# A change to a kernel

A Trainium2 kernel in Tile. Each change is traced through the code before it is run; then its result is given, and at the end why.

## The inputs

From the reference program:

~~~python
D_MODEL = 1024
BATCH = 1
SEQ = 512
DEPTH = 1
GDN_HEADS = 8
GDN_DK = 128
GDN_DV = 128
GDN_CONV = 4
GDN_CHUNK = 64
DIL_PATTERN = ((128, 1), (512, 4), (2048, 16))
DIL_HEADS_PER_GROUP = 4
DIL_HD = 128
DIL_BLOCK = 128
N_EXPERTS = 64
TOP_K = 8
N_GROUPS = 8
TOPK_GROUPS = 4
D_EXPERT = 256
D_SHARED = 256
ROUTE_SCALE = 2.5
MOE_TOKEN_BLOCK = 512
EPS = 1e-6
GDN_QK_W = GDN_HEADS * GDN_DK
GDN_V_W = GDN_HEADS * GDN_DV
N_DIL_GROUPS = len(DIL_PATTERN)
DIL_HEADS = N_DIL_GROUPS * DIL_HEADS_PER_GROUP
DIL_W = DIL_HEADS * DIL_HD
DIL_OUT_W = DIL_HEADS_PER_GROUP * DIL_HD
SPLIT_WIDTHS = (GDN_QK_W, GDN_QK_W, GDN_V_W, GDN_V_W, GDN_HEADS, GDN_HEADS,
                DIL_W, DIL_W, DIL_W, D_MODEL, D_MODEL)
IN_W = sum(SPLIT_WIDTHS)
SPLIT_OFFSETS = tuple(sum(SPLIT_WIDTHS[:i + 1]) for i in range(len(SPLIT_WIDTHS) - 1))
kernel_name = "hybrid_gdn_dilated_moe_adaln"
_drawn_inputs = setup_inputs
def setup_inputs(seed: int = 0) -> dict:
    key = jax.random.key(seed)
    ks = jax.random.split(key, 24)
    L, D, E = DEPTH, D_MODEL, N_EXPERTS
    nrm = lambda k, shape, scale: jax.random.normal(k, shape, jnp.float32) * scale
    dt = jnp.exp(jax.random.uniform(ks[7], (L, GDN_HEADS), jnp.float32, math.log(1e-3), math.log(1e-1)))
    return {
        "x": nrm(ks[0], (BATCH, SEQ, D), 1.0),
        "c": nrm(ks[1], (BATCH, D), 1.0),
        "w_ada": nrm(ks[2], (L, D, 6 * D), 0.5 * D ** -0.5),
        "b_ada": nrm(ks[3], (L, 6 * D), 0.02),
        "g_mix": 1.0 + nrm(ks[4], (L, D), 0.05),
        "w_in": nrm(ks[5], (L, D, IN_W), D ** -0.5),
        "gdn_conv_w": nrm(ks[6], (L, GDN_CONV, 2 * GDN_QK_W + GDN_V_W), 0.5),
        "gdn_a_log": jnp.log(jax.random.uniform(ks[8], (L, GDN_HEADS), jnp.float32, 1.0, 16.0)),
        "gdn_dt_bias": dt + jnp.log(-jnp.expm1(-dt)),
        "gdn_norm_g": 1.0 + nrm(ks[9], (L, GDN_DV), 0.05),
        "dil_q_norm_g": 1.0 + nrm(ks[10], (L, DIL_HD), 0.05),
        "dil_k_norm_g": 1.0 + nrm(ks[11], (L, DIL_HD), 0.05),
        "w_up_gdn": nrm(ks[12], (L, GDN_V_W, D), GDN_V_W ** -0.5),
        "w_up_dil": nrm(ks[13], (L, DIL_OUT_W, D), DIL_OUT_W ** -0.5),
        "w_out": nrm(ks[14], (L, D, D), D ** -0.5),
        "g_ffn": 1.0 + nrm(ks[15], (L, D), 0.05),
        "w_router": nrm(ks[16], (L, D, E), D ** -0.5),
        "router_bias": nrm(ks[17], (L, E), 0.01),
        "w_exp_gate": nrm(ks[18], (L, E, D, D_EXPERT), D ** -0.5),
        "w_exp_up": nrm(ks[19], (L, E, D, D_EXPERT), D ** -0.5),
        "w_exp_down": nrm(ks[20], (L, E, D_EXPERT, D), D_EXPERT ** -0.5),
        "w_sh_gate": nrm(ks[21], (L, D, D_SHARED), D ** -0.5),
        "w_sh_up": nrm(ks[22], (L, D, D_SHARED), D ** -0.5),
        "w_sh_down": nrm(ks[23], (L, D_SHARED, D), D_SHARED ** -0.5),
    }
def setup_inputs(seed=0):
    import zlib
    import numpy as np
    out = dict(_drawn_inputs(seed))
    spreads = {}
    factors = {'gdn_norm_g': 3.615, 'dil_q_norm_g': 8.0, 'dil_k_norm_g': 7.662}
    for name, (base, spread) in spreads.items():
        noise = np.random.default_rng([zlib.crc32(name.encode()), seed]).standard_normal(out[name].shape)
        drawn = base * np.exp(spread * noise) if base else spread * noise
        out[name] = __import__('jax').numpy.asarray(drawn.astype(out[name].dtype))
    for name, factor in factors.items():
        out[name] = (out[name] * factor).astype(out[name].dtype)
    return out
~~~

## The kernel

This version passes the check below. Parts that the changes do not touch are left out, as marked.

~~~python
from contextlib import ExitStack
import concourse.bass as bass
import concourse.tile as tile
from concourse import mybir
from concourse._compat import with_exitstack
from concourse.masks import make_identity
F32 = mybir.dt.float32
F32R = mybir.dt.float32r
BF16 = mybir.dt.bfloat16
I32 = mybir.dt.int32
AF = mybir.ActivationFunctionType
ALU = mybir.AluOpType
# ... lines 13 to 15 left out
P = 128
T = 512
D = 1024
KD = D // P
NT = T // P
# ... lines 21 to 24 left out
E = 64
NS = 4
NPAIR = (E - NS) // 2
NQ = NPAIR + NS
DOUBLE = 6
NJ = 31
# ... lines 31 to 35 left out
        self.tiles = tiles
        self.turn = {tag: 0 for tag in tiles}
    def tile(self, shape, dt, name=None, tag=None, bufs=None):
        ts = self.tiles[tag]
        self.turn[tag] += 1
        return ts[(self.turn[tag] - 1) % len(ts)]
def take(pool, specs):
    tiles = {}
    for tag, (shape, dt, bufs) in specs.items():
        tiles[tag] = []
        for _ in range(bufs):
            t = pool.tile(shape, dt, name="fx", tag=tag, bufs=bufs)
            tiles[tag].append(t)
    return Fixed(tiles)
class Builder:
    def __init__(self, ctx, tc, A, out, dbg=None, stop=None):
        self.ctx, self.tc, self.nc = ctx, tc, tc.nc
        self.A, self.out, self.dbg, self.stop = A, out, dbg or {}, stop
        self.const = ctx.enter_context(tc.tile_pool(name="const", bufs=1))
        self.ring = ctx.enter_context(tc.tile_pool(name="ring", bufs=2))
        self.dram = ctx.enter_context(tc.tile_pool(name="scratch", bufs=1, space=DRAM))
        self.psum = ctx.enter_context(tc.tile_pool(name="psum", bufs=2, space=PSUM))
    def ps_mm(self):
        t = self.psum.tile([P, 512], F32, name="ps_mm", tag="mm", bufs=3)
        return t
    def ps_tp(self):
        t = self.psum.tile([P, 512], F32, name="ps_tp", tag="tp", bufs=2)
        return t
# ... lines 64 to 69 left out
    def raw4(self):
        t = self.ring.tile([P, 1024], F32, name="raw4", tag="raw4", bufs=4)
        return t
    def split8(self, src, kd, n, pool_half=False):
        nc = self.nc
        hi = self.ring.tile([P, 2048], F32R, name="hi8", tag="hi8", bufs=2)
        lo = self.ring.tile([P, 2048], F32R, name="lo8", tag="lo8", bufs=2)
# ... lines 77 to 88 left out
        src = self.A["w_in"][0].rearrange("(k p) f -> p k f", p=P)[:, :, c0 : c0 + 256]
# ... lines 90 to 117 left out
        A = self.A
        cc = c.tile([P, KD], F32, name="cc")
        nc.scalar.dma_start(cc, A["c"][0].rearrange("(p k) -> p k", k=KD))
        th = c.tile([P, KD], F32, name="cth")
        nc.scalar.activation(th, cc, AF.Tanh, scale=0.5)
        nc.vector.scalar_tensor_tensor(th, th, 1.0, cc, op0=ALU.add, op1=ALU.mult)
# ... lines 124 to 135 left out
        ps = self.ps_tp()
# ... lines 137 to 148 left out
        src = self.A["w_ada"][0].rearrange("(p k) f -> p k f", k=KD)
# ... lines 150 to 158 left out
        acc = self.ring.tile([P, 256], F32, name="acc", tag="acc", bufs=2)
# ... lines 160 to 171 left out
                row = self.ring.tile([1, 256], F32, name="row", tag="row", bufs=2)
# ... lines 173 to 181 left out
    def ada_rows(self, b):
        nc = self.nc
        idx, bb = 2 + b // 4, b % 4
        acc = self.ada_block(idx * D + bb * 256)
        def done():
# ... lines 187 to 192 left out
            row = self.ring.tile([1, 256], F32, name="row", tag="row", bufs=2)
# ... lines 194 to 196 left out
    def input_stage(self, pool):
        nc, A = self.nc, self.A
# ... lines 199 to 217 left out
        def adar():
            if turn[0] % 4 == 1:
                two.append(pool.tile([P, 2048], F32, name="adar", tag="ekq", bufs=2))
# ... lines 221 to 223 left out
        turn = [0]
# ... lines 225 to 237 left out
        for k in range(KD):
            xk = xnT[k // 4][:, k % 4, :]
            eng = nc.gpsimd if k % 3 == 2 else nc.vector
# ... lines 241 to 244 left out
    def gdn_gates(self, pool):
        nc, A = self.nc, self.A
# ... lines 247 to 252 left out
        ps = self.ps_mm()
# ... lines 254 to 276 left out
        nc.scalar.activation(e, e, AF.Exp, scale=-1.0)
# ... lines 278 to 313 left out
    def conv_silu(self, pool, ps, col, out):
# ... lines 315 to 320 left out
        th = pool.tile([P, T], F32, name="cth2", tag="cth2", bufs=1)
        nc.scalar.activation(th, y, AF.Tanh)
        nc.vector.scalar_tensor_tensor(out, th, 1.0, y, op0=ALU.add, op1=ALU.mult)
# ... lines 324 to 342 left out
    def gdn_keys(self, pool):
# ... lines 344 to 349 left out
        for pair in range(4):
            kdec = pool.tile([P, HALF * NT, P], F32, name="kdec", tag="kdec", bufs=4)
            self.kdec.append(kdec)
            for j, pt in self.gdn_project(pool, "k", 2 * pair, lambda j: self.k_of(2 * pair + j)):
# ... lines 354 to 356 left out
                wd = pool.tile([P, NT], F32, name="wd", tag="wd", bufs=3)
# ... lines 358 to 401 left out
        nc.scalar.activation(gb, gb, AF.Exp, scale=-1.0)
        nc.gpsimd.tensor_tensor(gb, gb, self.incl[:, None, :].to_broadcast([P, NT, P]), op=ALU.mult)
        ps = self.ps_tp()
# ... lines 405 to 523 left out
    def gdn(self, dq0):
        nc, tc = self.nc, self.tc
        with tc.tile_pool(name="gdn", bufs=1, side="right", reuse_waits="tile") as pool:
# ... lines 527 to 562 left out
    def dil_project(self, pq, g, pr):
        nc = self.nc
        res, later = [], []
# ... lines 566 to 576 left out
        def turn(kind, dst, i2, qn):
            pt = self.ps_tp()
            for x in range(4):
                self.transpose(pt[:, x * P : (x + 1) * P], qn[:, x, :])
            ov = dst.rearrange("p h (i t) -> p i h t", t=P)[:, i2 * 2 : i2 * 2 + 2]
            iv = pt.rearrange("p (i h t) -> p i h t", i=2, h=2)
            if kind == "q":
                nc.scalar.mul(ov, iv, self.gqk)
            else:
                nc.scalar.copy(ov, iv)
# ... lines 587 to 609 left out
    def dil_attend(self, pool, g, pr, qT, kT, vv):
# ... lines 611 to 614 left out
        for i2 in range(2 if g else NT):
# ... lines 616 to 627 left out
            else:
                xs = slice(i2 * 2, i2 * 2 + 2)
                lo = P if i2 == 0 else 0
# ... lines 631 to 675 left out
        nc.gpsimd.iota(r4, pattern=[[0, 4], [1, 32]], base=0, channel_multiplier=0)
        nc.gpsimd.iota(rp, pattern=[[0, 4], [0, 32]], base=0, channel_multiplier=1)
# ... lines 678 to 708 left out
    def dil_exchange(self, pool, pr, gs):
# ... lines 710 to 712 left out
        for g in gs:
            sd = self.dram.tile([T, 2, 2], F32, name="sd%d%d" % (g, pr))
            src, dst = (inorder, strided) if g == 0 else (strided, inorder)
# ... lines 716 to 719 left out
    def dil_mix(self, pool, pr):
# ... lines 721 to 724 left out
        for hf in range(2):
            xs = slice(4 * hf, 4 * hf + 4)
            eng = nc.vector if hf else nc.gpsimd
# ... lines 728 to 736 left out
        hi = self.opool.tile([P, 2, T], F32R, name="ybh", tag="o4", bufs=4)
        lo = self.opool.tile([P, 2, T], F32R, name="ybl", tag="o4", bufs=4)
# ... lines 739 to 753 left out
        self.yaT = [ypool.tile([P, H, T], F32R, name="yaT%d" % s, tag="y16", bufs=2) for s in range(2)]
# ... lines 755 to 762 left out
    def dilated(self, ypool, dq0):
# ... lines 764 to 767 left out
        with tc.tile_pool(name="dil", bufs=1, side="right", reuse_waits="tile") as pool:
# ... lines 769 to 786 left out
    def merge(self, pool):
# ... lines 788 to 790 left out
        A = self.A
# ... lines 792 to 795 left out
        for m2 in range(4):
# ... lines 797 to 815 left out
            for j in range(2):
# ... lines 817 to 820 left out
                hi, lo = [mT[s][m // 4][:, m % 4, :] for s in range(2)]
# ... lines 822 to 824 left out
    def meta_constants(self, late):
        nc, c = self.nc, self.meta
        A = self.A
# ... lines 828 to 845 left out
        nc.gpsimd.iota(io, pattern=[[1, P]], base=0, channel_multiplier=0)
        self.iota = c.tile([P, P], F32, name="iota")
        nc.vector.tensor_copy(self.iota, io)
        self.iota1 = c.tile([P, P], BF16, name="iota1")
        nc.vector.tensor_scalar_add(self.iota1, self.iota, 1.0)
        self.rows = c.tile([P, NT], I32, name="rows")
        nc.gpsimd.iota(self.rows, pattern=[[P, NT]], base=0, channel_multiplier=1)
# ... lines 853 to 858 left out
        self.iota2 = c.tile([P, P], BF16, name="iota2")
        nc.vector.tensor_scalar_add(self.iota2, self.iota1, float(P))
        self.rv = self.opool.tile([P, NT, NQ, 9], BF16, name="rv", tag="o4", bufs=4)
# ... lines 862 to 874 left out
        self.posm, self.posx = [tb[:, 256 + x : 256 + x + NT * NQ].rearrange("p (i q) -> p i q", q=NQ)
                                for x in (0, NT * NQ)]
        self.sp3 = tb[:, 528 : 528 + NT * 2 * NPAIR].rearrange("p (i s q) -> p i s q", i=NT, s=2)
        self.wab = tb[:, 768 : 768 + NT * 2 * NPAIR].rearrange("p (i s q) -> p i s q", i=NT, s=2)
        self.thr = tb[:, 528 : 528 + NT * E].rearrange("p (i e) -> p i e", e=E)
# ... lines 880 to 889 left out
        self.idx = c.tile([P, NQ + DOUBLE], I32, name="idx")
        self.cmb = c.tile([P, NQ + DOUBLE, 2], F32, name="cmb")
# ... lines 892 to 894 left out
    def route(self, a, b):
        nc, n = self.nc, b - a
        th = self.thr[:, a:b]
        sel4 = self.ring.tile([P, NT, E], F32, name="r_sel", tag="row", bufs=2)
        g8 = self.ring.tile([P, NT, 8, 8], F32, name="r_g8", tag="row", bufs=2)
        sel = sel4[:, 0:n]
# ... lines 901 to 905 left out
        gs, mg, m8, sm = [self.rsm[:, x, 0:n] for x in range(4)]
# ... lines 907 to 918 left out
        for i in range(n):
            nc.vector.max(out=m8[:, i], in_=sel[:, i])
            nc.vector.match_replace(out=rep[:, i], in_to_replace=m8[:, i], in_values=sel[:, i],
                                    imm_value=-2.0 * BIG)
        mask = self.maskb[:, a:b]
        nc.vector.tensor_tensor(mask, rep[:, 0:n], sel, op=ALU.not_equal)
        for i in range(a, b):
            nc.vector.tensor_tensor(self.pre[:, i + 1, :], self.pre[:, i, :], self.maskb[:, i, :], op=ALU.add)
        nc.vector.tensor_scalar(th, th, 1.0, 1e-30, op0=ALU.add, op1=ALU.max)
        for i in range(n):
# ... lines 929 to 935 stand in the diff
        nc = self.nc
        nc.vector.tensor_copy(dst[0], src)
        nc.vector.tensor_tensor(r, src, dst[0], op=ALU.subtract)
# ... lines 939 to 941 left out
    def positions(self):
        nc = self.nc
        self.split3([self.rv[:, :, NPAIR:NQ, 3 + x] for x in range(3)], self.comb[:, :, 0:NS],
                    self.sp3[:, :, 0, 0:NS])
        ps = self.ps_tp()
        o = ps[:, 0 : NT * NS].rearrange("p (i q) -> p i q", q=NS)
        nc.tensor.matmul(o, self.strict, self.maskb[:, :, 0:NS], start=True, stop=False)
# ... lines 949 to 951 left out
    def pair_experts(self):
        nc, c = self.nc, self.meta
        pc = self.ps_tp()
        nc.tensor.matmul(pc[0:E, 0:1], self.pre[:, NT, :], self.onesb[:, 0:1], start=True, stop=True)
        nc.tensor.matmul(pc[0:E, 1 : 1 + E], self.onesb[:, 0:E], self.pre[:, NT, :], start=True, stop=True)
        kc, kr = self.keyc, self.keyr
        nc.vector.scalar_tensor_tensor(kc, pc[0:E, 0:1], 64.0, kc, op0=ALU.mult, op1=ALU.add)
        nc.vector.scalar_tensor_tensor(kr, pc[0:E, 1 : 1 + E], 64.0, kr, op0=ALU.mult, op1=ALU.add)
        rank = c.tile([E, 1], F32, name="rank")
        nc.vector.scalar_tensor_tensor(kr, kr, kc, self.ones[0:E, 0:E], op0=ALU.is_gt, op1=ALU.mult, accum_out=rank)
        self.perm = c.tile([E, 2 * NPAIR], F32, name="perm")
        nc.vector.tensor_scalar(self.perm, self.ranks, rank, None, op0=ALU.is_equal)
        pi = self.ps_tp()
        nc.tensor.matmul(pi[0:1, 0 : 2 * NPAIR], self.ipf[0:E], self.perm, start=True, stop=True)
        self.wi = c.tile([1, 2 * NPAIR], I32, name="wi")
        nc.vector.tensor_copy(self.wi, pi[0:1, 0 : 2 * NPAIR])
    def pair_weights(self):
        nc, c = self.nc, self.meta
        ct = self.dq0.tile([P, T], F32, name="ct", tag="qn", bufs=1)[0:E].rearrange("e (i t) -> e i t", t=P)
        pt = self.ps_tp()
        for i in range(NT):
            self.transpose(pt[0:E, i * P : (i + 1) * P], self.comb[:, i, :])
        nc.scalar.copy(ct, pt[0:E].rearrange("e (i t) -> e i t", t=P))
        n2 = 2 * NPAIR
        pw = self.ps_tp()
        for i in range(NT):
            nc.tensor.matmul(pw[:, i * n2 : (i + 1) * n2], ct[:, i, :], self.perm, start=True, stop=True)
        w4 = pw[:, 0 : NT * n2].rearrange("p (i s q) -> p i s q", i=NT, s=2)
        nc.scalar.copy(self.wab, w4)
        mk = self.mk = c.tile([P, NT, 2, NPAIR], BF16, name="mk")
        nc.vector.tensor_single_scalar(mk, w4, 0.0, op=ALU.not_equal)
        nc.vector.tensor_tensor(mk[:, :, 0], mk[:, :, 0], mk[:, :, 1], op=ALU.is_gt)
    def pair_rows(self):
        nc, c, mk = self.nc, self.meta, self.mk
        n2 = 2 * NPAIR
        pre = self.pre2
        for i in range(NT):
            nc.vector.tensor_tensor(pre[:, i + 1], pre[:, i], mk[:, i], op=ALU.add)
        po = self.ps_tp()
        o = po[:, 0 : NT * n2]
        o4 = o.rearrange("p (i s q) -> p i s q", i=NT, s=2)
        flat = lambda x: x.rearrange("p i s q -> p (i s q)")
        nc.tensor.matmul(o, self.strict, flat(mk), start=True, stop=False)
        nc.tensor.matmul(o, self.onesb, flat(pre[:, 0:NT]), start=False, stop=True)
        cnt = po[:, NT * n2 : NT * n2 + n2]
        nc.tensor.matmul(cnt, self.onesb, pre[:, NT].rearrange("p s q -> p (s q)"), start=True, stop=True)
        u = self.sp3
        nc.vector.scalar_tensor_tensor(u, o4, 1.0, mk, op0=ALU.add, op1=ALU.mult)
        pos = self.posm[:, :, 0:NPAIR]
        cb = cnt[:, NPAIR:n2]
        nc.vector.tensor_tensor(pos, mk[:, :, 0], cb[:, None, :].to_broadcast([P, NT, NPAIR]), op=ALU.mult)
        nc.vector.tensor_tensor(pos, pos, u[:, :, 0], op=ALU.add)
        nc.vector.tensor_tensor(pos, pos, u[:, :, 1], op=ALU.add)
        rw = self.rv[:, :, 0:NPAIR, 3:9].rearrange("p i q (s x) -> p i s q x", x=3)
        for s in range(2):
            self.split3([rw[:, :, s, :, x] for x in range(3)], self.wab[:, :, s], u[:, :, s])
        self.two = c.tile([P, DOUBLE], F32, name="two")
# ... lines 1009 to 1018 stand in the diff
            nc.sync.dma_start(raw, src[:, s])
            nc.scalar.copy(hi[:, s], raw)
            nc.vector.tensor_sub(lo[:, s], raw, hi[:, s].bitcast(F32))
        return hi, lo
    def output_stage(self, late, ypool, dq0):
        nc, A = self.nc, self.A
        self.dq0 = dq0
        mT = self.mT
        wo = A["w_out"][0].rearrange("(k p) f -> p k f", p=P)
        def t4(tag, name):
            x = dq0.tile([P, D], F32, name=name, tag=tag, bufs=1)
# ... lines 1030 to 1043 left out
        for b in range(2):
            cs = slice(b * 256, b * 256 + 256)
            for j in range(2):
                ks = slice(4 * j, 4 * j + 4)
                raw = self.raw4().rearrange("p (k n) -> p k n", n=256)
# ... lines 1049 to 1084 left out
        def turn(i):
            hp = hps[i]
            if 1 <= i <= 2:
                x = late.tile([P, 2, 2, 4, P], F32R, name="xs", tag="mT0%d" % (i - 1), bufs=1)
                xh, xl = [[x[:, s, kk] for kk in range(2)] for s in range(2)]
            else:
                xh, xl = [[late.tile([P, 4, P], F32R, name="xs", tag="gt%d" % s, bufs=2) for _ in range(2)]
                          for s in range(2)]
            for kk in range(2):
                pt = self.ps_mm() if i % 2 else self.ps_tp()
                for j in range(4):
                    k = kk * 4 + j
                    self.transpose(pt[:, j * P : (j + 1) * P], hp[:, k * P : (k + 1) * P])
                p3 = pt.rearrange("p (k t) -> p k t", t=P)
                nc.scalar.copy(xh[kk], p3)
                nc.vector.tensor_sub(xl[kk], p3, xh[kk].bitcast(F32))
            xs[i] = lambda s, k: (xh, xl)[s][k // 4][:, k % 4, :]
# ... lines 1102 to 1122 stand in the diff
        for i in range(NT):
# ... lines 1124 to 1148 stand in the diff
        router(2)
        router(3)
        self.route(0, NT)
        shared_up(1)
        shared_down(0)
        self.positions()
# ... lines 1155 to 1187 stand in the diff
        nc = self.nc
        ps = self.ps_sm()
        for j in range(2):
            self.transpose(ps[:, j * P : (j + 1) * P], th[:, j:256:2])
        p, tag, bufs = pools[1]
        hi = p.tile([P, 2, P], F32R, name="sw_h", tag=tag, bufs=bufs)
        p, tag, bufs = pools[2]
        lo = p.tile([P, 2, P], F32R, name="sw_l", tag=tag, bufs=bufs)
        p3 = ps[:, 0:256].rearrange("p (j t) -> p j t", t=P)
# ... lines 1197 to 1211 stand in the diff
        two, one = list(range(DOUBLE)), list(range(DOUBLE, NPAIR))
        for j in range(NPAIR):
            u = (two if (j % 5 == 1 and two) else one).pop(0)
            w = NS + 2 * j
            if u < DOUBLE:
# ... lines 1217 to 1231 stand in the diff
        nc.vector.scalar_tensor_tensor(m[:, :, 0], m[:, :, 2], self.npad, m[:, :, 0], op0=ALU.mult, op1=ALU.add)
        nc.vector.tensor_scalar(idx, m[:, :, 0], self.pad, None, op0=ALU.add)
        w = m[:, :, 3:9].rearrange("p k (s x) -> p k s x", x=3)
        nc.vector.tensor_tensor(cmb, w[:, :, :, 0], w[:, :, :, 1], op=ALU.add)
        nc.vector.tensor_tensor(cmb, cmb, w[:, :, :, 2], op=ALU.add)
    def expert_tiles(self, late, dq0):
# ... lines 1238 to 1243 stand in the diff
        self.fx = Fixed({"xh": [late.tile([P, 4, P], F32R, name="xh", tag="gt%d" % (x // 2), bufs=2) for x in range(4)],
                         "xl": [], "sw_h": [sw[0][:, x] for x in range(2)], "sw_l": [sw[1][:, x] for x in range(2)]})
        self.fx.turn["xl"] = 0
        self.xg = []
        for tag in ("dq", "dk"):
            x = dq0.tile([P, D], F32, name="xg", tag=tag, bufs=1)
            nc.gpsimd.memset(x, 0.0)
            self.xg.append(x)
        self.wt = [[None, None], [None, None]]
        self.ys = []
    def weight_set(self, w, part):
        t = self.wt[w % 2]
# ... lines 1256 to 1282 stand in the diff
        for j in range(2):
            s = slice(j * 1024, j * 1024 + 1024)
            raw = self.raw_tile()
            load(raw, 2, j)
            nc.scalar.copy(dh[:, s], raw)
            nc.vector.tensor_sub(dl[:, s], raw, dh[:, s].bitcast(F32))
    def gather(self, n, idx):
        xg = self.xg[n % 2]
        self.nc.gpsimd.indirect_dma_start(out=xg, out_offset=None, in_=self.h2d,
                                          in_offset=bass.IndirectOffsetOnAxis(ap=idx, axis=0), bounds_check=T - 1,
# ... lines 1293 to 1297 left out
    def tile_rows(self, xg):
        nc = self.nc
        xh, xl = [[self.fx.tile([P, 4, P], F32R, tag=tag) for _ in range(2)] for tag in ("xh", "xl")]
        for kk in range(2):
# ... lines 1302 to 1306 left out
            nc.scalar.copy(xh[kk], p3)
            nc.vector.tensor_sub(xl[kk], p3, xh[kk].bitcast(F32))
        return xh, xl
    def gate_up(self, x, w, mid):
        nc = self.nc
        g = self.weight_set(w, 0)
        au = self.ps_sm()
        o = au.rearrange("p (a f) -> p a f", a=2)
        for k in range(KD):
# ... lines 1316 to 1324 stand in the diff
        d = self.weight_set(w, 1)
        for n in range(2):
            for k in range(2):
                c = k * D + n * 512
                r = [d[s][:, c : c + 512] for s in range(2)]
# ... lines 1330 to 1336 stand in the diff
        slots, rows, x, out = {}, {}, {}, {}
        sw = ((self.ring, "acc", 2), (self.fx, "sw_h", 2), (self.fx, "sw_l", 2))
        def begin(n):
            if n < len(tiles):
                slots[n] = prepare(n)
                rows[n] = self.gather(n, slots[n][0])
        def weights(kind, w):
            if w in final:
                kind(w, lambda raw, a, j: load(w, raw, a, j))
        def finish(e, hh):
# ... lines 1347 to 1351 left out
            if last:
                y = self.ytile()
                for h in range(2):
                    cs = slice(h * 512, h * 512 + 512)
                    nc.vector.tensor_mul(y[:, cs], out[n][h], self.gt2[:, cs])
                del out[n]
                self.scatter(slots[n][0], y)
            if final[w] == e:
                weights(self.down_weights, w + 2)
        self.load_ins = None
        weights(self.gate_up_weights, 0)
        if between[0]:
            between[0]()
        begin(0)
        begin(1)
# ... lines 1367 to 1390 stand in the diff
        if len(self.ys) < 2:
            if self.ys:
                y = self.dq0.tile([P, D], F32, name="y", tag="dv", bufs=1)
            else:
                y = self.opool.tile([P, D], F32, name="y", tag="o4", bufs=4)
            self.ys.append(y)
        return self.ys[self.yturn % 2 - 1]
# ... lines 1398 to 1406 stand in the diff
        def load(w, raw, a, j):
            if w < NS:
                with self.behind():
                    self.load_ins = nc.sync.dma_start(raw, self.wexp[a][w][:, j * 1024 : j * 1024 + 1024]).ins
            else:
                u = self.pairs[w - NS]
                self.dyn_load(w, self.wi[:, u : u + 1], raw, a, j)
        self.run([ws for _, _, ws in self.jobs], prepare, load, between)
        self.overflow()
    def dyn_load(self, w, number, raw, a, j):
# ... lines 1417 to 1420 left out
        src = self.wexp[a][bass.ds(self.xreg[w % 2], 1), :, j * 1024 : j * 1024 + 1024]
# ... lines 1422 to 1425 left out
    def extra_table(self):
# ... lines 1427 to 1430 left out
        ps = self.ps_tp()
# ... lines 1432 to 1478 left out
        nc.vector.tensor_scalar(bu, bu, 1.0, float(P), op0=ALU.add, op1=ALU.mult)
# ... lines 1480 to 1482 left out
        oh = c.tile([NQ, NJ], F32, name="o_ohj")
        nc.vector.tensor_scalar(oh, eu[0:NQ], self.ipf[0:NQ], None, op0=ALU.is_equal)
        pj = self.ps_tp()
        for s in range(2):
            nc.tensor.matmul(pj[0:1, s * NJ : (s + 1) * NJ], ids[:, s : s + 1], oh, start=True, stop=True)
# ... lines 1488 to 1493 left out
    def extra_slot(self, u):
        nc, c = self.nc, self.meta
# ... lines 1496 to 1502 stand in the diff
        nc.vector.tensor_scalar(pos, pos, self.bu[:, u : u + 1], None, op0=ALU.subtract)
        rv = c.tile([P, NT, 9], BF16, name="o_rv", tag="o_rv", bufs=2)
        rw = c.tile([P, NT, 9], F32, name="o_rw", tag="o_rw", bufs=2)
        for i in range(NT):
            s2 = sel[:, 256 : 256 + 9 * NQ].rearrange("p (x q) -> p x q", q=NQ)
            nc.vector.tensor_tensor(s2, self.rv[:, i].rearrange("p q x -> p x q"),
                                    oh[:, None, :].to_broadcast([P, 9, NQ]), op=ALU.mult)
            nc.vector.tensor_reduce(rw[:, i], s2, axis=AX.X, op=ALU.add)
        nc.vector.tensor_copy(rv, rw)
# ... lines 1512 to 1524 stand in the diff
                                     "o_rw": ([P, NT, 9], F32, 2), "o_idx": ([P, 1], I32, 4),
                                     "o_cmb": ([P, 1, 2], F32, 4)})
        def block(b, w0):
            n = nc.values_load(self.bits[:, b : b + 1], min_val=0, max_val=16)
            with tc.If(n > 0):
                self.run([[2 * x, 2 * x + 1] for x in range(1 << b)], lambda x: self.extra_slot(w0 + x),
                         lambda w, raw, a, j: self.dyn_load(w, self.wj[:, w % 2 * NJ + w0 + w // 2 :][:, 0:1], raw, a, j))
# ... lines 1532 to 1536 left out
def hybrid_kernel(ctx, tc, A, out, dbg=None, stop=None):
# ... lines 1538 to 1542 left out
    b.acc = out[0]
    b.opool = ctx.enter_context(tc.tile_pool(name="opool", bufs=2, side="right", reuse_waits="tile"))
# ... lines 1545 to 1547 left out
    b.ypool = ctx.enter_context(tc.tile_pool(name="ypool", bufs=2, side="right", reuse_waits="tile"))
    b.dilated(b.ypool, dq0)
    b.meta = ctx.enter_context(tc.tile_pool(name="meta", bufs=1, reuse_waits="tile"))
# ... lines 1551 to 1572 left out
~~~

## The check

Each version is built for the chip and then run in the instruction-level simulator with its race detector on. The run must end, and the outputs must be finite and agree with the reference within bounds. A version can fail by a data race, a semaphore race, a deadlock, NaN or inf, wrong values, a read of memory that it has not written, or a refusal by the build. The simulator fills memory that was never written with NaN and refuses most reads of bytes that still belong to an earlier tile. Tile gives a tile its slot at its first write; tiles of one tag take their slots in the order in which the code first writes them, while other ready work may be reordered; a deadlock over slots is found when the kernel is built.

## Change 1, to the kernel above

~~~diff
--- before.py
+++ after.py
@@ -929,7 +929,7 @@
             nc.vector.scalar_tensor_tensor(self.comb[:, a + i], th[:, i], 1.0, mask[:, i], op0=ALU.mult, op1=ALU.mult,
                                            accum_out=sm[:, i, 0:1])
         nc.vector.reciprocal(sm[:, :, 0:1], sm[:, :, 0:1])
-        nc.vector.tensor_scalar_mul(sm[:, :, 0:1], sm[:, :, 0:1], 1.25)
+        nc.vector.tensor_scalar_mul(sm[:, :, 0:1], sm[:, :, 0:1], 2.5)
         nc.vector.tensor_tensor(self.comb[:, a:b], self.comb[:, a:b], sm[:, :, 0:1].to_broadcast([P, n, E]),
                                 op=ALU.mult)
     def split3(self, dst, src, r):
@@ -1009,10 +1009,8 @@
         nc.vector.tensor_copy(self.two, cnt[:, 0:DOUBLE])
         nc.vector.tensor_tensor(self.two, self.two, cb[:, 0:DOUBLE], op=ALU.add)
         nc.vector.tensor_scalar(self.two, self.two, P + 0.5, -float(P), op0=ALU.is_gt, op1=ALU.mult)
-    def split_flat(self, src):
-        nc = self.nc
-        hi = self.ring.tile([P, 2048], F32R, name="hi8", tag="hi8", bufs=2)
-        lo = self.ring.tile([P, 2048], F32R, name="lo8", tag="lo8", bufs=2)
+    def split_flat(self, src, hi, lo):
+        nc = self.nc
         for j in range(2):
             s = slice(j * 1024, j * 1024 + 1024)
             raw = self.raw4()
@@ -1102,21 +1100,21 @@
         def router(i):
             lg = self.ps_sm()
             self.mm3(lg[:, 0:E], xs[i], lambda s, k: self.wr[s][:, k, :], KD)
-            nc.scalar.activation(self.thr[:, i], lg[:, 0:E], AF.Tanh, scale=0.5)
+            self.hold = nc.scalar.activation(self.thr[:, i], lg[:, 0:E], AF.Tanh, scale=0.5).ins
         ths = {}
         def shared_up(i):
             au = self.ps_sm()
             for a in range(2):
                 self.mm3(au[:, a * 256 : a * 256 + 256], xs[i],
                          lambda s, k: sgu[a][s][:, k * 256 : k * 256 + 256], KD)
-            ths[i] = self.gated(((self.ring, "acc", 2),), au, 0.5)
+            ths[i] = self.gated(((self.meta, "sh_t", 2),), au, 1.0)
         def shared_down(i):
             hh = self.turned((None, (late, "sh_h", 1), (late, "sh_l", 1)), ths[i])
             y = dq0.tile([P, D], F32, name="ysh", tag="dv", bufs=1) if i % 2 else wt.rearrange("p n t -> p (n t)")
             for n in range(2):
                 ps = self.ps_mm()
                 self.mm3(ps, lambda s, k: hh[s][:, k, :],
-                         lambda s, k: sd[:, s, k * D + n * 512 : k * D + n * 512 + 512], 2)
+                         lambda s, k: sd[s][:, k * D + n * 512 : k * D + n * 512 + 512], 2)
                 cs = slice(n * 512, n * 512 + 512)
                 nc.vector.tensor_mul(y[:, cs], ps, self.gt2[:, cs])
             self.scatter(self.rows[:, i : i + 1], y)
@@ -1124,25 +1122,21 @@
             half(i, 0)
         half(0, 1)
         half(1, 1)
-        sgu = [self.split_flat(A[n][0].rearrange("(p k) f -> p (k f)", k=KD)) for n in ("w_sh_gate", "w_sh_up")]
-        sd = ypool.tile([P, 2, 2 * D], F32R, name="shd", tag="y16", bufs=2)
-        wd = A["w_sh_down"][0].rearrange("(p j) d -> p (j d)", j=2)
-        for j in range(2):
-            s = slice(j * D, j * D + D)
-            raw = self.raw4()
-            nc.sync.dma_start(raw, wd[:, s])
-            nc.scalar.copy(sd[:, 0, s], raw)
-            nc.vector.tensor_sub(sd[:, 1, s], raw, sd[:, 0, s].bitcast(F32))
+        ring8 = lambda: [self.ring.tile([P, 2048], F32R, name=tag, tag=tag, bufs=2) for tag in ("hi8", "lo8")]
+        su = ypool.tile([P, 2, 2048], F32R, name="shu", tag="y16", bufs=2)
+        sgu = [self.split_flat(A[n][0].rearrange("(p k) f -> p (k f)", k=KD), *t)
+               for n, t in (("w_sh_gate", ring8()), ("w_sh_up", [su[:, s] for s in range(2)]))]
+        sd = self.split_flat(A["w_sh_down"][0].rearrange("(p j) d -> p (j d)", j=2), *ring8())
         norm(0)
         half(2, 1)
+        turn(0)
         norm(1)
         half(3, 1)
+        turn(1)
+        router(0)
         norm(2)
-        turn(0)
         norm(3)
-        turn(1)
         shared_up(0)
-        router(0)
         turn(2)
         router(1)
         turn(3)
@@ -1155,33 +1149,30 @@
         self.make_jobs()
         self.expert_tiles(late, dq0)
         def slots():
-            for k in range(NS):
-                self.tile_slot(k, nc.vector)
+            self.four_slots(0)
             shared_up(2)
+            self.pair_experts()
             shared_down(1)
+            self.pair_weights()
+            shared_up(3)
+            self.pair_rows()
         def rest():
-            self.pair_experts()
-            shared_up(3)
-            self.pair_weights()
-            shared_down(2)
             xl = late.tile([P, 4, 4, P], F32R, name="xl", tag="mT00", bufs=1)
             self.fx.tiles["xl"] = [xl[:, x] for x in range(4)]
             rx = late.tile([P, 2, 1024], F32, name="rx", tag="mT01", bufs=1)
             self.raws[8:10] = [rx[:, x] for x in range(2)]
         def pairs():
+            shared_down(2)
+            self.four_slots(4)
             shared_down(3)
-            self.pair_rows()
-            for k in range(NS, 8):
-                self.tile_slot(k, nc.vector)
-        self.experts((slots, rest, pairs))
+        self.experts((slots, rest, pairs, None))
     def swiglu(self, pools, au, comb):
         return self.turned(pools, self.gated(pools, au, comb))
     def gated(self, pools, au, comb):
         nc = self.nc
         p, tag, bufs = pools[0]
         th = p.tile([P, 256], F32, name="sw_t", tag=tag, bufs=bufs)
-        nc.scalar.activation(th, au[:, 0:256], AF.Tanh, scale=0.5)
-        nc.vector.scalar_tensor_tensor(th, th, 1.0, au[:, 0:256], op0=ALU.add, op1=ALU.mult)
+        nc.scalar.activation(th, au[:, 0:256], AF.Silu)
         nc.vector.scalar_tensor_tensor(th, th, comb, au[:, 256:512], op0=ALU.mult, op1=ALU.mult)
         return th
     def turned(self, pools, th):
@@ -1197,15 +1188,15 @@
         nc.scalar.copy(hi, p3)
         nc.vector.tensor_sub(lo, p3, hi.bitcast(F32))
         return hi, lo
-    def slot(self, m, col, eng, iota):
-        nc = self.nc
-        ps = self.ps_mm()
+    def slot(self, ps, col, eng, iota):
+        nc = self.nc
         oh = self.ring.tile([P, NT, P], BF16, name="oh", tag="row", bufs=2)
         for i in range(NT):
-            pos, vals = col(i)
-            eng.tensor_scalar(oh[:, i, :], iota, pos, None, op0=ALU.is_equal)
-            nc.tensor.matmul(ps[:, 0:9], oh[:, i, :], vals, start=(i == 0), stop=(i == NT - 1))
-        nc.scalar.copy(m, ps[:, 0:9])
+            eng.tensor_scalar(oh[:, i, :], iota, col(i)[0], None, op0=ALU.is_equal)
+        def sums():
+            for i in range(NT):
+                nc.tensor.matmul(ps(), oh[:, i, :], col(i)[1], start=(i == 0), stop=(i == NT - 1))
+        return sums
     def make_jobs(self):
         self.jobs = [(NPAIR + e, False, [e]) for e in range(NS)]
         self.pairs = []
@@ -1217,15 +1208,31 @@
                 self.jobs.append((u, True, [w]))
             self.jobs.append((u, False, [w, w + 1]))
             self.pairs += [u, NPAIR + u]
-    def tile_slot(self, k, eng):
+    def tile_slot(self, k, eng, ps=None):
         nc = self.nc
         q, second, _ = self.jobs[k]
         m = self.slm[:, (k // 4) % 3]
-        self.slot(m[:, k % 4, :], lambda i: (self.posm[:, i, q : q + 1], self.rv[:, i, q, :]), eng,
-                  self.iota2 if second else self.iota1)
-        if k % 4 == 3:
-            ks = slice(k - 3, k + 1)
-            self.slot_out(m, self.idx[:, ks], self.cmb[:, ks])
+        bank = []
+        def place():
+            if not bank:
+                bank.append(ps[:, k % 4 * 9 : k % 4 * 9 + 9] if ps is not None else self.ps_tp()[:, 0:9])
+            return bank[0]
+        sums = self.slot(place, lambda i: (self.posm[:, i, q : q + 1], self.rv[:, i, q, :]), eng,
+                         self.iota2 if second else self.iota1)
+        def rest():
+            sums()
+            if ps is None:
+                nc.scalar.copy(m[:, k % 4, :], bank[0])
+            elif k % 4 == 3:
+                nc.scalar.copy(m.rearrange("p k x -> p (k x)"), ps[:, 0:36])
+            if k % 4 == 3:
+                ks = slice(k - 3, k + 1)
+                self.slot_out(m, self.idx[:, ks], self.cmb[:, ks])
+        return rest
+    def four_slots(self, k):
+        ps = self.ps_tp()
+        for x in range(k, k + 4):
+            self.tile_slot(x, self.nc.vector, ps)()
     def slot_out(self, m, idx, cmb):
         nc = self.nc
         nc.vector.tensor_tensor(m[:, :, 0], m[:, :, 0], m[:, :, 1], op=ALU.add)
@@ -1238,6 +1245,7 @@
         nc = self.nc
         rx = [late.tile([P, 2, 1024], F32, name="rx", tag="mT1%d" % x, bufs=1) for x in range(2)]
         self.raws = [rx[x // 2][:, x % 2] for x in range(4)] + [None] * 6
+        self.raw_order = (0, 1, 2, 3, 4, 5, 6, 7, 0, 1, 2, 3, 4, 5, 8, 9, 0, 1, 6, 7, 2, 3, 4, 5, 8, 9)
         self.turn = 0
         self.low_pool = [1, 1, 1, 1, 0, 1, 0, 1]
         sw = [late.tile([P, 2, 2, P], F32R, name="sw%d" % x, tag="wr%d" % x, bufs=1) for x in range(2)]
@@ -1256,27 +1264,30 @@
         if t[part] is None:
             if part == 0:
                 wpool, tag = ((self.hpool, "t16"), (self.ypool, "y16"))[w % 2]
-                t[0] = [wpool.tile([P, 2, KD, 256], F32R, name="w" + tag, tag=tag, bufs=2) for _ in range(2)]
+                t[0] = [wpool.tile([P, 2, 2, 4, 256], F32R, name="w" + tag, tag=tag, bufs=2) for _ in range(2)]
             else:
                 t[1] = [self.ring.tile([P, 2048], F32R, name=tag, tag=tag, bufs=2) for tag in ("hi8", "lo8")]
         return t[part]
     def raw_tile(self):
-        x = self.turn
+        n = self.turn
         self.turn += 1
-        x = x % 8 if x < 12 else (x - 4) % 10
-        return self.raw4() if 4 <= x < 8 else self.raws[x]
+        x = self.raw_order[n if n < 16 else 16 + (n - 16) % 10]
+        if self.raws[x] is None:
+            self.raws[x] = self.raw4()
+        return self.raws[x]
     def gate_up_weights(self, w, load):
         nc = self.nc
-        gh, gl = self.weight_set(w, 0)
+        g = self.weight_set(w, 0)
         for j in range(2):
             for a in range(2):
                 raw = self.raw_tile()
                 load(raw, a, j)
                 rv = raw.rearrange("p (k f) -> p k f", f=256)
-                ks = slice(4 * j, 4 * j + 4)
-                nc.scalar.copy(gh[:, a, ks, :], rv)
+                gh, gl = [g[j][:, s, a] for s in range(2)]
+                with self.tc.issue_after(self.hold) if self.hold and w == 1 else ExitStack():
+                    nc.scalar.copy(gh, rv)
                 eng = nc.gpsimd if (self.low_pool.pop(0) if self.low_pool else a == 1 and j == 0) else nc.vector
-                eng.tensor_sub(gl[:, a, ks, :], rv, gh[:, a, ks, :].bitcast(F32))
+                eng.tensor_sub(gl, rv, gh.bitcast(F32))
     def down_weights(self, w, load):
         nc = self.nc
         dh, dl = self.weight_set(w, 1)
@@ -1316,9 +1327,10 @@
             if k == 6:
                 mid()
             l = [x[s][k // 4][:, k % 4, :] for s in range(2)]
-            nc.tensor.matmul(o, l[0], g[0][:, :, k, :], start=(k == 0), stop=False)
-            nc.tensor.matmul(o, l[0], g[1][:, :, k, :], start=False, stop=False)
-            nc.tensor.matmul(o, l[1], g[0][:, :, k, :], start=False, stop=(k == KD - 1))
+            r = [g[k // 4][:, s, :, k % 4, :] for s in range(2)]
+            nc.tensor.matmul(o, l[0], r[0], start=(k == 0), stop=False)
+            nc.tensor.matmul(o, l[0], r[1], start=False, stop=False)
+            nc.tensor.matmul(o, l[1], r[0], start=False, stop=(k == KD - 1))
         return au
     def down(self, ps, hh, w, first, last):
         nc = self.nc
@@ -1330,7 +1342,7 @@
                 nc.tensor.matmul(ps[n], hh[0][:, k, :], r[0], start=first and k == 0, stop=False)
                 nc.tensor.matmul(ps[n], hh[0][:, k, :], r[1], start=False, stop=False)
                 nc.tensor.matmul(ps[n], hh[1][:, k, :], r[0], start=False, stop=last and k == 1)
-    def run(self, tiles, prepare, load, between=(None, None, None)):
+    def run(self, tiles, prepare, load, between=(None,) * 4):
         nc = self.nc
         flat = [(n, a, w) for n, ws in enumerate(tiles) for a, w in enumerate(ws)]
         final = {w: e for e, (n, a, w) in enumerate(flat)}
@@ -1367,24 +1379,29 @@
         if between[1]:
             between[1]()
         x[0] = self.tile_rows(rows.pop(0))
+        weights(self.gate_up_weights, 1)
+        self.hold = None
         weights(self.down_weights, 0)
-        if between[2]:
-            between[2]()
-        weights(self.gate_up_weights, 1)
-        weights(self.down_weights, 1)
         th = None
         for e, (n, a, w) in enumerate(flat):
-            if a == 0:
+            if a == 0 and e:
                 begin(n + 2)
             if a == len(tiles[n]) - 1 and n + 1 < len(tiles):
                 x[n + 1] = self.tile_rows(rows.pop(n + 1))
             hh = []
             au = self.gate_up(x[n], w, lambda: hh.append(self.turned(sw, th)) if e else None)
+            if final[w] == e:
+                weights(self.gate_up_weights, w + 2)
+            if e == 0:
+                weights(self.down_weights, 1)
+                if between[2]:
+                    between[2]()
+                begin(2)
             if e:
                 finish(e - 1, hh[0])
+            if e == 1 and between[3]:
+                between[3]()
             th = self.gated(sw, au, slots[n][1][:, a : a + 1])
-            if final[w] == e:
-                weights(self.gate_up_weights, w + 2)
         finish(len(flat) - 1, self.turned(sw, th))
     def ytile(self):
         self.yturn = getattr(self, "yturn", 0) + 1
@@ -1398,9 +1415,12 @@
     def experts(self, between):
         nc = self.nc
         self.xreg = {}
+        later = []
         def prepare(n):
-            if n >= 2 and n + 6 < len(self.jobs):
-                self.tile_slot(n + 6, nc.gpsimd)
+            if later:
+                later.pop()()
+            if n >= 3 and n + 5 < len(self.jobs):
+                later.append(self.tile_slot(n + 5, nc.gpsimd))
             if n == 16:
                 self.extra_table()
             return self.idx[:, n : n + 1], self.cmb[:, n]
@@ -1496,7 +1516,7 @@
         oh = self.ring.tile([P, 256], F32, name="o_oh", tag="acc", bufs=2)[:, 0:NQ]
         nc.vector.tensor_scalar(oh, self.iota[:, 0:NQ], self.eu[:, u : u + 1], None, op0=ALU.is_equal)
         pos = c.tile([P, NT], F32, name="o_pos", tag="o_pos", bufs=2)
-        sel = self.ring.tile([P, 1024], F32, name="o_sel", tag="raw4", bufs=4)
+        sel = self.raw_tile()
         s3 = sel[:, 0 : NT * NQ].rearrange("p (i q) -> p i q", q=NQ)
         nc.vector.tensor_tensor(s3, self.posx, oh[:, None, :].to_broadcast([P, NT, NQ]), op=ALU.mult)
         nc.vector.tensor_reduce(pos, s3, axis=AX.X, op=ALU.add)
@@ -1512,13 +1532,15 @@
         idx = c.tile([P, 1], I32, name="o_idx", tag="o_idx", bufs=4)
         cmb = c.tile([P, 1, 2], F32, name="o_cmb", tag="o_cmb", bufs=4)
         m = self.slm[:, u % 3, 3:4]
-        self.slot(m[:, 0, :], lambda i: (pos[:, i : i + 1], rv[:, i, :]), nc.gpsimd, self.iota1)
+        ps = self.ps_tp()[:, 0:9]
+        self.slot(lambda: ps, lambda i: (pos[:, i : i + 1], rv[:, i, :]), nc.gpsimd, self.iota1)()
+        nc.scalar.copy(m[:, 0, :], ps)
         self.slot_out(m, idx, cmb)
         return idx, cmb[:, 0]
     def overflow(self):
         nc, tc = self.nc, self.tc
         ps = [P, 512]
-        self.ring = take(self.ring, {"raw4": ([P, 1024], F32, 4), "row": ([P, NT, P], BF16, 2),
+        self.ring = take(self.ring, {"row": ([P, NT, P], BF16, 2),
                                      "acc": ([P, 256], F32, 2)})
         self.psum = take(self.psum, {"mm": (ps, F32, 3), "tp": (ps, F32, 2), "sm": (ps, F32, 3)})
         self.meta = take(self.meta, {"o_pos": ([P, NT], F32, 2), "o_rv": ([P, NT, 9], BF16, 2),
~~~

### Trace

1. The hunks, in order.
   - Route scale goes from 1.25 to 2.5.
   - `split_flat` takes `hi, lo` from its caller.
   - `router` keeps `self.hold`. `shared_up` uses meta tag `sh_t` (2 × 1 KiB) and factor 1.0. `shared_down` reads `sd[s]`.
   - The gate weights go to ring `hi8/lo8`, the up weights to one `y16`, the down weights to the second `hi8/lo8` pair. `turn` and `router(0)` move earlier.
   - `slots/rest/pairs` are redistributed. `gated` uses Silu.
   - `slot`/`tile_slot` split into compares and a deferred `sums`. `four_slots` puts four 9-column groups in one `tp` bank.
   - `raw_order` indexes ten persistent raw buffers, and raw4 tiles are taken once.
   - Gate/up tiles become `[P,2,2,4,256]`, one per k half. `run` is reordered.
   - `prepare` defers sums by one call. `extra_slot` uses `raw_tile` and `tp`, and `overflow` no longer takes raw4.

2. Scale. The old code forms (tanh(a/2)+1)·a = 2·silu(a), multiplied by a combination weight scaled by 1.25, or by 0.5 for the shared expert. The new code forms silu(a), scaled by 2.5 and 1.0. The products are equal. Silu is one of the functions the Trainium skill's ScalarE page lists. An SBUF output from a PSUM input is legal on ScalarE. The page warns that a function absent from the active set gives garbage, and adds that a back-end pass normally places the load. How the simulator evaluates Silu is not printed, so a small risk stays open.

3. `split_flat` shapes. `su[:, s]` is [P,2048], and two 1024 slices fill it. `sd[s]` is [P,2048] = 2·D, and `k * D + n * 512` reaches at most 1024+512+512 = 2048. All bytes read are written. Callers in the left-out lines cannot be checked.

4. Moved turns. `turn(1)` writes `mT00`, which presumably held `mT`. It now follows `half(3, 1)`, the last `half`. `turn(0)` uses gt0/gt1 and reads `hps[0]`, which `norm(0)` should set. `router(0)` follows `turn(0)`, so `xs[0]` exists. `turn(3)` takes gt again: `xs[0]` was read by `router(0)` and `shared_up(0)`, both earlier. Earlier holders of gt stand in left-out lines.

5. `sh_t` with two slots: up(0), up(1), down(0), up(2), down(1), up(3), down(2), down(3). Each third tile comes after the reader of the first. The 2 KiB growth in meta cannot be totalled from the printed lines.

6. `y16`: `su` holds one slot and is last read in `shared_up(3)`, inside `slots`. `gate_up_weights` for w=1, which takes two `y16` tiles, is called after `rest`. The order agrees.

7. `hi8/lo8`, two slots each. First writes in code order: gate, sd, down set 0, down set 1. Set 0 takes the gate slot, free after `shared_up(3)`. Set 1 needs the `sd` slot, yet `weights(self.down_weights, 1)` stands before `between[2]()`, where `shared_down(2)` and `shared_down(3)` still read `sd`. Does this close a cycle?
   - The blocked work is the copies and subtractions into set 1, and `finish(1)` after them.
   - `shared_down(2)` needs `ths[2]`, `sd`, late `sh_h/sh_l`, one `sm` bank and two `mm` banks. No `mm` tile for expert output is open yet, as `finish(0)` comes later. In `sm`, `au` of e=0 holds one of three.
   - `shared_down(3)` needs `dv`, whose later user is `ytile`.
   - The set 1 loads use raws 8 and 9 (n=14, 15), taken by no instruction of `pairs`.
   - `four_slots(4)` takes `tp` and `row`, neither held by set 1.

   Nothing in `pairs` needs set 1. Slots are given at first write, and ready work may pass a blocked copy, so the shared readers run, `sd` is released and set 1 proceeds. The inversion costs time but makes no cycle.

8. Raw order. guw0: 0–3. guw1: 4–7 (four raw4 tiles, exactly its bufs). dw0: 0,1. guw2: 2,3,4,5. dw1: 8,9, assigned by `rest` beforehand. From n=16 the ten-entry tail cycles through all ten buffers. Each earlier content is consumed by its copy and subtraction in code before the reuse. In `overflow` all ten exist, so `raw4()` is not called. `extra_slot` needs 256+9·34 = 562 of 1024 columns. Whether `extra_table` asks for tag raw4 is not shown.

9. `gate_up` layout: `g[j][:, s, a]` is [P,4,256], matching `rv`. `g[k // 4][:, s, :, k % 4, :]` is [P,2,256], matching `o`. k=0, k=5 and k=7 pick (0,0), (1,1) and (1,3), which `ks` formerly covered.

10. Deferred slots, 40 jobs. `prepare(3)` compares for job 8, `prepare(4)` sums it. Job 11 is compared at n=6 and summed at n=7, where `slot_out` fills idx 8–11 before `prepare(8)`. Last: job 39 at n=34, summed at n=35, needed from 36. Jobs 0–3 come from `slots`, 4–7 from `pairs`, before `begin(2)`. Each deferred `oh` is read before the next is made, within two `row` slots.

11. `four_slots` bank. Each `start` clears bits of the whole bank, but every group of four finishes in code before the next starts. The PSUM page says `first_mm` clears bits, not data, so finished columns survive. The one-hot compares share VectorE, are equally ready and come in code order, and matmuls complete in program order. ScalarE copies all 36 columns only after the fourth group. Later groups accumulate nothing across one another.

12. `run`. `begin(2)` gathers into xg[0] after `tile_rows(0)`. `begin(3)`, at e=1, follows `tile_rows(1)`. The `w + 2` gate weights follow `gate_up(w)`, and down set 1 is written before `finish(1)`. For expert registers, the gate load of w+2 and the following down load of w+1 have opposite parity. `self.wi` is made in `slots`, before w=4. In `overflow`, `self.hold` is None, so `issue_after` is skipped. At w=1 the hold is an earlier ScalarE instruction, a forward edge.

13. `pair_rows` moves into `slots`. Its `mk`, `wab` and `perm` come from the two calls before it. `sp3` and `thr` share bytes, but `route` ended earlier. `posm` pair columns and `rv` are written before `four_slots(4)`.

14. Weighing. No printed line yields a certain fault. The riskiest access is the set 1 write over the `sd` slot, closed because the last readers of `sd` are `shared_down(2)` and `(3)`, which need nothing from that set. Residual risks are unseen users of raw4 or `split_flat`, space, and Silu. The forecast is a pass.

Verdict before the run: it passes the check (chance of passing: 75 in 100).

### Result

The version passed the check.

## Why change 1 passed

A near version deadlocked:

~~~text
DeadlockException: Deadlock detected!
Tile fx_15573 (needed by I-15656, InstTensorTensor from kernel.py::1509) is waiting for a slot of tag 'raw4' of pool 'ring' (bufs=4); all of that tag's slots are held by raw4_9032, raw4_9036, raw4_9042, raw4_9046.
If the tiles on a line above must be live at the same time, raise bufs= for their tag or give some of them another tag.
  line 1577, in kernel: with tile.TileContext(nc) as tc:
~~~

From that version to this one (the hunks that bear on the fault; 17 others are left out):

~~~diff
--- before.py
+++ after.py
@@ -1265,5 +1272,5 @@
         n = self.turn
         self.turn += 1
-        x = self.raw_order[n if n < 26 else 16 + (n - 16) % 10]
+        x = self.raw_order[n if n < 16 else 16 + (n - 16) % 10]
         if self.raws[x] is None:
             self.raws[x] = self.raw4()
@@ -1505,5 +1517,5 @@
         nc.vector.tensor_scalar(oh, self.iota[:, 0:NQ], self.eu[:, u : u + 1], None, op0=ALU.is_equal)
         pos = c.tile([P, NT], F32, name="o_pos", tag="o_pos", bufs=2)
-        sel = self.ring.tile([P, 1024], F32, name="o_sel", tag="raw4", bufs=4)
+        sel = self.raw_tile()
         s3 = sel[:, 0 : NT * NQ].rearrange("p (i q) -> p i q", q=NQ)
         nc.vector.tensor_tensor(s3, self.posx, oh[:, None, :].to_broadcast([P, NT, NQ]), op=ALU.mult)
@@ -1527,5 +1541,5 @@
         nc, tc = self.nc, self.tc
         ps = [P, 512]
-        self.ring = take(self.ring, {"raw4": ([P, 1024], F32, 4), "row": ([P, NT, P], BF16, 2),
+        self.ring = take(self.ring, {"row": ([P, NT, P], BF16, 2),
                                      "acc": ([P, 256], F32, 2)})
         self.psum = take(self.psum, {"mm": (ps, F32, 3), "tp": (ps, F32, 2), "sm": (ps, F32, 3)})
~~~

The riskiest place is the fixed overflow memory. `raw_tile` now keeps each buffer: `if self.raws[x] is None: self.raws[x] = self.raw4()`. Entries 4 to 7 therefore hold all four slots of ring tag `raw4`, and later weight loads, those in `overflow` included, reuse them, so they cannot be released before then.

The near version kept the same persistence, but `overflow` still listed `"raw4": ([P, 1024], F32, 4)` in `take`, and `extra_slot` took its `sel` from that tag. Its message fits: a tile named `fx`, the name `take` gives, waits for `raw4` while four `raw4_…` tiles hold every slot. The waiting InstTensorTensor is the first write of `sel`, the product with `self.posx`, which the second hunk's header places at line 1509 of the near version; the holders' last users are likely the overflow loads.

This version writes `sel = self.raw_tile()` and drops `raw4` from `take`. By then all ten `self.raws` entries exist, so no fifth tile is asked for. `sel` needs 256 + 9·34 = 562 of 1024 columns.

The starting kernel had the same `take` line, protected by `return self.raw4() if 4 <= x < 8`: before `overflow`, each such turn made a fresh tile, so old ones could be released. The deciding rule, slots held while a tile has later users, comes from the code and the message.

On a chip. No chip run of this version is shown, and a pass in the simulator leaves that open.

The trace in hindsight. The forecast was right. Step 8 decided it: "In `overflow` all ten exist, so `raw4()` is not called", with `extra_slot` on `raw_tile`. It did not spell out that a remaining `raw4` request there would deadlock.

One detail is false: step 13 lists `perm` among what `pair_rows` needs, but its printed body does not read it; `pair_weights` does. The conclusion of that step stands. Recounted: 4 + 30 + 6 = 40 jobs; job 39 is compared at n=34 and summed at n=35; raw entries 8 and 9 fall at n=14 and 15; the tail names all ten buffers.

Step 11 rests its order on compares being "equally ready", which is a guess about the scheduler. Steps 3, 4, 5 and 8 met left-out lines. The pass settles, for the checker, space in meta, Silu, the `hi8/lo8` inversion of step 7 and any `raw4` request in `extra_table`.

To carry over. When a change turns per-use tiles of a tag into tiles kept for the rest of the kernel, look for every later request on that tag, including ones made through a fixed set such as `take`, and compare the total with its bufs.
